# A change to a kernel

A Trainium2 kernel in raw Bass. Each change is traced through the code before it is run; then its result is given, and at the end why.

## The inputs

From the reference program:

~~~python
D_MODEL = 1024
BATCH = 1
SEQ = 256
DEPTH = 2
HEAD_DIM = 64
N_Q_HEADS = 8
N_KV_HEADS = 2
GQA_GROUP = N_Q_HEADS // N_KV_HEADS
ATTN_WIDTH = N_Q_HEADS * HEAD_DIM
KV_WIDTH = N_KV_HEADS * HEAD_DIM
WINDOW = 128
BLOCK = 128
CONV_WIDTH = D_MODEL - ATTN_WIDTH
CONV_KERNEL = 31
IN_PROJ_WIDTH = ATTN_WIDTH + 2 * KV_WIDTH + 2 * CONV_WIDTH
D_FF_DENSE = 2816
N_EXPERTS = 8
TOP_K = 2
D_FF_EXPERT = 3584
N_DENSE = (DEPTH + 1) // 2
N_MOE = DEPTH // 2
NORM_EPS = 1e-6
kernel_name = "hybrid_swa_sink_conformer_moe"
_drawn_inputs = setup_inputs
def setup_inputs(seed: int = 0) -> dict:
    key = jax.random.key(seed)
    ks = jax.random.split(key, 24)
    f32 = jnp.float32
    nrm = lambda k, shape, scale: jax.random.normal(k, shape, f32) * scale
    return {
        "x": nrm(ks[0], (BATCH, SEQ, D_MODEL), 1.0),
        "attn_norm_g": 1.0 + nrm(ks[1], (DEPTH, D_MODEL), 0.02),
        "w_in": nrm(ks[2], (DEPTH, D_MODEL, IN_PROJ_WIDTH), D_MODEL ** -0.5),
        "q_norm_g": 1.0 + nrm(ks[3], (DEPTH, HEAD_DIM), 0.02),
        "k_norm_g": 1.0 + nrm(ks[4], (DEPTH, HEAD_DIM), 0.02),
        "sinks": nrm(ks[5], (DEPTH, N_Q_HEADS), 0.5),
        "conv_w": nrm(ks[6], (DEPTH, CONV_KERNEL, CONV_WIDTH), CONV_KERNEL ** -0.5),
        "conv_b": nrm(ks[7], (DEPTH, CONV_WIDTH), 0.02),
        "conv_ln_g": 1.0 + nrm(ks[8], (DEPTH, CONV_WIDTH), 0.02),
        "conv_ln_b": nrm(ks[9], (DEPTH, CONV_WIDTH), 0.02),
        "w_out": nrm(ks[10], (DEPTH, D_MODEL, D_MODEL), D_MODEL ** -0.5),
        "ffn_norm_g": 1.0 + nrm(ks[11], (DEPTH, D_MODEL), 0.02),
        "dense_w_gate": nrm(ks[12], (N_DENSE, D_MODEL, D_FF_DENSE), D_MODEL ** -0.5),
        "dense_w_up": nrm(ks[13], (N_DENSE, D_MODEL, D_FF_DENSE), D_MODEL ** -0.5),
        "dense_w_down": nrm(ks[14], (N_DENSE, D_FF_DENSE, D_MODEL), D_FF_DENSE ** -0.5),
        "w_router": nrm(ks[15], (N_MOE, D_MODEL, N_EXPERTS), D_MODEL ** -0.5),
        "moe_w_gate": nrm(ks[16], (N_MOE, N_EXPERTS, D_MODEL, D_FF_EXPERT), D_MODEL ** -0.5),
        "moe_w_up": nrm(ks[17], (N_MOE, N_EXPERTS, D_MODEL, D_FF_EXPERT), D_MODEL ** -0.5),
        "moe_w_down": nrm(ks[18], (N_MOE, N_EXPERTS, D_FF_EXPERT, D_MODEL), D_FF_EXPERT ** -0.5),
    }
def setup_inputs(seed=0):
    import zlib
    import numpy as np
    out = dict(_drawn_inputs(seed))
    spreads = {}
    factors = {'q_norm_g': 3.058, 'k_norm_g': 5.324, 'sinks': 2.879}
    for name, (base, spread) in spreads.items():
        noise = np.random.default_rng([zlib.crc32(name.encode()), seed]).standard_normal(out[name].shape)
        drawn = base * np.exp(spread * noise) if base else spread * noise
        out[name] = __import__('jax').numpy.asarray(drawn.astype(out[name].dtype))
    for name, factor in factors.items():
        out[name] = (out[name] * factor).astype(out[name].dtype)
    return out
~~~

## The kernel

This version passes the check below. Parts that the changes do not touch are left out, as marked.

~~~python
from contextlib import ExitStack
import concourse.bass as bass
from concourse import mybir
F32 = mybir.dt.float32
F32R = mybir.dt.float32r
I32 = mybir.dt.int32
BF16 = mybir.dt.bfloat16
ALU = mybir.AluOpType
ACT = mybir.ActivationFunctionType
AX = mybir.AxisListType
P = 128
WINDOW = 128
# ... lines 13 to 15 left out
TERMS = ((0, 0), (0, 1), (1, 0))
def hybrid_trunk(nc, x, attn_norm_g, w_in, q_norm_g, k_norm_g, sinks, conv_w, conv_b, conv_ln_g,
                 conv_ln_b, w_out, ffn_norm_g, dense_w_gate, dense_w_up, dense_w_down,
                 w_router, moe_w_gate, moe_w_up, moe_w_down, out):
    _, S, D = x.shape
    L, _, IN_W = w_in.shape
    HD = q_norm_g.shape[1]
    NH = sinks.shape[1]
    TAPS, CW = conv_w.shape[1], conv_w.shape[2]
    AW = NH * HD
    KVW = (IN_W - AW - 2 * CW) // 2
    NKV = KVW // HD
    DFF = dense_w_gate.shape[2]
    NE, EFF = moe_w_gate.shape[1], moe_w_gate.shape[3]
# ... lines 30 to 47 left out
    assert NB == 2 and KC == 8 and CC == 4 and HD == 64 and NKV == 2 and NH == 8 and L == 2
    FRONT_SLOTS = 11
    DG = DFF // 256
    EG = EFF // 512
# ... lines 52 to 54 left out
    PAIR = 6 * 2 * EG
    S_OVER = S_MOE + NE * EG * 6
    OVER = 6 * EG
    def at(i, per, const):
        return const if i is None else i * per + const
    with ExitStack() as ctx:
# ... lines 61 to 81 left out
        ident = sb("ident", [P, P])
# ... lines 83 to 141 left out
        ps = ctx.enter_context(nc.psum_tensor("ps", [P, 8, 512], F32))
# ... lines 143 to 151 left out
        LAST_STEP = (NE - 1) * EG
# ... lines 153 to 187 left out
        prod_t = work_a[:, 2560:3072]
# ... lines 189 to 215 left out
        w_low_done = sem("w_low_done")
# ... lines 217 to 264 left out
        act_turned = sem("act_turned")
# ... lines 266 to 334 left out
        def overflow_passes(eng, n_passes, one_pass, at_end=None):
            with eng.If(n_passes > 0):
# ... lines 337 to 341 left out
                if at_end is not None:
# ... lines 343 to 351 left out
        def shifted_copy(half, j, g):
            start = 2 * half * PITCH + j
            return (hrep[half][QUAD * j:QUAD * (j + 1), g, :],
# ... lines 355 to 357 left out
        def _(sp):
            def load(s, src, k, i=None, per=0):
                if s >= RAW_RING:
                    sp.wait_ge(w_low_done, at(i, per, s - RAW_RING + 1))
                if i is not None:
                    sp.sem_inc(slot_claimed, 1)
                sp.dma_start(raw_slot(s, k), src).then_inc(landed[s % RAW_RING], 16)
            def front(l):
                b = S_FRONT[l]
                def channels(half, m):
                    col = (VAL, GATE)[m] + half * CW // 2
                    load(b + CHANNEL_SLOT[half, m], w_in_v[l, :, :, col:col + CW // 2], 8)
# ... lines 370 to 393 left out
            def replicate_second(l):
# ... lines 395 to 397 left out
                for n, (first, end) in enumerate(SECOND):
# ... lines 399 to 404 left out
            def gate_up(s, e, g, i, per, half=(0, 1)):
                for n in half:
                    v = (eg_v, eu_v)[n]
                    for j in range(2):
                        load(s + 2 * n + j, v[e, :, 4 * j:4 * j + 4, 512 * g:512 * g + 512], 4, i, per)
            def down(s, e, g, i, per):
                for j in range(2):
                    load(s + j, ed_v[e, :, 4 * g + 2 * j:4 * g + 2 * j + 2, :], 2, i, per)
            def expert_steps(s, experts, following, i, per):
                groups = [(e, g) for e in experts for g in range(EG)]
                for n, (e, g) in enumerate(groups):
                    after = groups[n + 1] if n + 1 < len(groups) else following
                    if after is not None:
                        gate_up(s + 6 * n, *after, i, per)
                    down(s + 6 * n + (4 if after is not None else 0), e, g, i, per)
            def bcast(ap):
                return ap.partition_broadcast(P)
            def constants():
                for r, v in enumerate((conv_b, conv_ln_g, conv_ln_b)):
                    sp.dma_start(vec_rows[L * CC * r:L * CC * (r + 1), :], v.rearrange("l (c p) -> (l c) p", p=P)).then_inc(consts_loaded, 16)
                for r in range(2):
                    for n, g in enumerate((q_norm_g, k_norm_g)):
                        sp.dma_start(vec_rows[VEC + n * L:VEC + (n + 1) * L, r * HD:(r + 1) * HD], g).then_inc(consts_loaded, 16)
# ... lines 428 to 440 left out
            gate_up(S_MOE, 0, 0, None, 0, (0,))
            replicate_second(1)
            gate_up(S_MOE, 0, 0, None, 0, (1,))
            def one_pass(e, m):
                gate_up(S_OVER, e, 0, m, OVER)
# ... lines 446 to 448 left out
            for n, (hf, t) in enumerate(((0, 0), (0, 1), (1, 0), (1, 1))):
                sp.wait_ge(combined, 5 + n)
                sp.dma_start(out_v[:, t, hf * 512:(hf + 1) * 512], xr[:, t, hf * 512:(hf + 1) * 512]).then_inc(out_stored, 16)
            sp.wait_ge(out_stored, 16 * 2 * NB)
        @block.gpsimd
        def _(pool):
            pool.sem_inc(y_free, 1)
            pool.memset(ident[:, :], 0.0).then_inc(ident_ready, 1)
            pool.wait_ge(ident_ready, 1)
            pool.affine_select(out=ident[:, :], in_=ident[:, :], compare_op=ALU.not_equal, fill=1.0, base=0,
# ... lines 459 to 599 left out
            def fetch_rows(rows, done, fetched):
                for n, (b, r) in enumerate(ROWS):
# ... lines 602 to 616 left out
        def _(act):
            def high(s, i=None, per=0):
                act.wait_ge(landed[s % RAW_RING], at(i, per // RAW_RING * 16, 16 * (s // RAW_RING + 1)))
                if s >= PART_RING:
                    act.wait_ge(w_used, at(i, per, s - PART_RING + 1))
# ... lines 622 to 629 left out
            def opening():
                def high_part(s, n):
                    part = slice(n * SLOT // 4, (n + 1) * SLOT // 4)
# ... lines 633 to 697 left out
            def front(l):
# ... lines 699 to 707 left out
                def gate(half):
                    act.wait_ge(gate_scaled, 2 * l + half + 1)
                    act.activation(sig[half], sig[half], ACT.Sigmoid).then_inc(sig_done, 1)
# ... lines 711 to 727 left out
                act.activation(qkr[:, :], qkss[:, :], ACT.Sqrt, scale=1.0 / HD, bias=eps_t[:, :]).then_inc(qk_rms_done, 1)
# ... lines 729 to 779 left out
            def gather_high(i, per, e):
                for j in range(2):
                    act.wait_ge(gathered, at(i, 2 * per, 2 * e + j + 1))
                    act.activation(xg[0][:, 4 * j:4 * j + 4, e % 2, :], ps[:, (3, 6)[j], :].rearrange("p (k c) -> p k c", k=4), ACT.Copy).then_inc(xg_high_done, 1)
            def act_copy(n, k, i, per_n):
                act.wait_ge(act_turned, at(i, per_n, n + k + 1))
                act.activation(act_part[0][:, k % 2, :], ps[:, 2, :], ACT.Copy).then_inc(act_high_done, 1)
            def expert_steps(s, n, e, experts, following, i, pers):
                per_s, per_n, per_e = pers
                for k in range(experts * EG):
                    last = k == experts * EG - 1 and not following
                    t = s + 6 * k
                    if not last:
                        high(t + 2, i, per_s)
                    first = i is None and k == 0
                    if not first and (not last or i is not None):
                        act_copy(n, k, i, per_n)
                    if not last:
                        high(t + 3, i, per_s)
                        if first:
                            act_copy(n, k, i, per_n)
                        act.wait_ge(w_used, at(i, per_s, t + 2))
                        act.activation(silu_t, ps[:, 0, :], ACT.Silu).then_inc(silu_done, 1)
                        high(t + 4, i, per_s)
                        high(t + 5, i, per_s)
                        if k % EG == GATHER_AT and (k // EG + 1 < experts or following):
                            gather_high(i, per_e, e + k // EG + 1)
                        high(t + 6, i, per_s)
                        if i is None and k == experts * EG - 2:
                            act_copy(n, k + 1, i, per_n)
                        high(t + 7, i, per_s)
                    if i is None and k == LAST_STEP:
                        act.wait_ge(slot_turned, 1)
                        act.activation(slot_of[:, :, :], ps[:, 3, 0:NB * P].rearrange("p (b t) -> p b t", b=NB), ACT.Copy).then_inc(slot_copied, 1)
                    if i is None and last:
                        for hf in range(2):
                            act.wait_ge(y_half, hf + 1)
                            act.activation(y_part[0][:, hf * 512:(hf + 1) * 512], ps[:, 4 + hf, :], ACT.Copy).then_inc(y_high_done, 1)
                    elif k % EG == EG - 1:
                        x_ = e + k // EG
                        act.wait_ge(w_used, at(i, per_s, t + (2 if last else 6)))
                        act.wait_ge(y_free, at(i, per_e, x_ + 1))
                        act.activation(y_sb, ps[:, 4:6, :].rearrange("p a n -> p (a n)"), ACT.Copy).then_inc(y_copied, 1)
            for n, g in enumerate((attn_norm_g, ffn_norm_g)):
# ... lines 824 to 837 left out
            act.activation(act_part[0][:, 0, :], prod_t, ACT.Copy).then_inc(act_high_done, 1)
            high(b + 4)
            for f in range(DG - 1):
# ... lines 841 to 847 left out
                act.activation(act_part[0][:, 1 - u, :], prod_t, ACT.Copy).then_inc(act_high_done, 1)
# ... lines 849 to 855 left out
            for n, k in enumerate(BY_BANK):
# ... lines 857 to 869 left out
            def one_pass(e, m):
# ... lines 871 to 878 left out
                expert_steps(S_OVER + 4, NE * EG, NE, 1, False, m, (OVER, EG, 1))
            overflow_passes(act, passes_in_all(act), one_pass)
        @block.vector
        def _(dve):
# ... lines 883 to 887 left out
            def low(s, i=None, per=0):
                dve.wait_ge(w_high_done, at(i, per, s + 1))
                r, q = s % RAW_RING, s % PART_RING
                dve.tensor_tensor(w_part[1][:, q, :], raw[:, r, :], w_part[0][:, q, :], ALU.subtract).then_inc(w_low_done, 1)
            def low_half(s, n):
                dve.wait_ge(w_high_done, s + 1)
                part = slice(n * SLOT // 2, (n + 1) * SLOT // 2)
# ... lines 895 to 901 left out
            def spread(q):
                for b in range(NB):
                    dve.wait_ge(rms_done, 2 * q + b + 1)
                    link(dve.reciprocal(rstd[:, q, b:b + 1], rms[:, q, b:b + 1]))
                    dve.tensor_scalar(diag[:, b, :], ident[:, :], rstd[:, q, b:b + 1], None, ALU.mult).then_inc(diag_done, 1)
# ... lines 907 to 913 left out
            HALVES = [(b, slice(h * D // 2, (h + 1) * D // 2)) for b in range(NB) for h in range(2)]
# ... lines 915 to 926 left out
            def opening():
                dve.wait_ge(gain_spread, 1)
                dve.tensor_copy(gcols[:, :], ps[:, 6, 0:2 * L * KC]).then_inc(gain_ready, 1)
                def low_part(s, n):
                    part = slice(n * SLOT // 4, (n + 1) * SLOT // 4)
# ... lines 932 to 993 left out
            def front(l):
# ... lines 995 to 1000 left out
                def scale_val(half):
                    dve.wait_ge(w_used, b + CHANNEL_SLOT[half, 0] + 1)
                    dve.wait_ge(rstd_copied, 2 * l + 1)
                    by_row_rstd(hpad[:, 2 * half:2 * half + 2, PAD:PAD + S], ps[:, 4 + half, :].rearrange("p (c t) -> p c t", c=2)).then_inc(val_scaled, 1)
                def scale_gate(half):
                    dve.wait_ge(w_used, b + CHANNEL_SLOT[half, 1] + 1)
                    by_row_rstd(sig[half], ps[:, 6 + half, :].rearrange("p (c t) -> p c t", c=2)).then_inc(gate_scaled, 1)
                def glu(half):
                    dve.wait_ge(val_scaled, 2 * l + half + 1)
                    dve.wait_ge(sig_done, 2 * l + half + 1)
                    dve.tensor_tensor(hpad[:, 2 * half:2 * half + 2, PAD:PAD + S], hpad[:, 2 * half:2 * half + 2, PAD:PAD + S],
                                      sig[half], ALU.mult).then_inc(glu_done, 1)
# ... lines 1013 to 1016 left out
                if l == 0:
# ... lines 1018 to 1020 left out
                    dve.tensor_scalar(qkg[:, 0, :], ps[:, 3, L * P + VEC:L * P + VEC + L], HD ** -0.5, None, ALU.mult).then_inc(prm_ready, 1)
# ... lines 1022 to 1028 left out
                dve.tensor_reduce(qkss_b[:, :, 0:NH], q_sq.rearrange("p b (h d) -> p b h d", d=HD), AX.X, ALU.add).then_inc(qk_ss_done, 1)
                low(b + 7)
                dve.wait_ge(qk_sq_done, 4 * l + 4)
                dve.tensor_reduce(qkss_b[:, :, NH:], k_sq.rearrange("p b (h d) -> p b h d", d=HD), AX.X, ALU.add).then_inc(qk_ss_done, 1)
# ... lines 1033 to 1035 left out
                kr = qkr_b[:, :, NH:].unsqueeze(3).to_broadcast([P, NB, NKV, HD])
                k_ps = ps[:, 2, :].rearrange("p (b m d) -> p b m d", b=NB, d=HD)[:, :, 0:NKV, :]
                for r in range(2):
                    dve.tensor_tensor(kdup[:, :, :, r, :], k_ps, kr, ALU.mult).then_inc(qk_ready, 1)
                dve.tensor_tensor(q_n.rearrange("p b (h d) -> p b h d", d=HD), ps[:, 0:2, :].rearrange("p b (h d) -> p b h d", d=HD),
                                  qkr_b[:, :, 0:NH].unsqueeze(3).to_broadcast([P, NB, NH, HD]), ALU.mult).then_inc(qk_ready, 1)
# ... lines 1042 to 1108 left out
            def first_low():
                for n, k in enumerate(BY_BANK):
# ... lines 1111 to 1122 left out
            def combine(n, fetched):
                b, r = ROWS[n]
                dve.wait_ge(fetched, 16 * (n + 1))
                if fetched is late_fetched or n:
                    dve.wait_ge(combined, n + (8 if fetched is late_fetched else 0))
                dve.scalar_tensor_tensor(out=xr[:, b, :], in0=xrows[:, :], scalar=top_w[:, r, b:b + 1],
                                         in1=xr[:, b, :], op0=ALU.mult, op1=ALU.add).then_inc(combined, 1)
            def gather_low(i, per, e):
                for j in range(2):
                    dve.wait_ge(xg_high_done, at(i, 2 * per, 2 * e + j + 1))
# ... lines 1133 to 1135 left out
            def y_low(hf):
                dve.wait_ge(y_high_done, hf + 1)
                dve.tensor_tensor(y_part[1][:, hf * 512:(hf + 1) * 512], ps[:, 4 + hf, :],
                                  y_part[0][:, hf * 512:(hf + 1) * 512], ALU.subtract).then_inc(y_low_done, 1)
            def add_scattered(hf, b):
                dve.wait_ge(scattered, 2 * hf + b + 1)
                dve.scalar_tensor_tensor(out=xr[:, b, hf * 512:(hf + 1) * 512], in0=ps[:, 2 * hf + b, :], scalar=last_w[:, b:b + 1],
                                         in1=xr[:, b, hf * 512:(hf + 1) * 512], op0=ALU.mult, op1=ALU.add).then_inc(combined, 1)
# ... lines 1144 to 1146 left out
            def expert_steps(s, n, e, experts, following, i, pers):
                per_s, per_n, per_e = pers
                for k in range(experts * EG):
                    last = k == experts * EG - 1 and not following
                    t = s + 6 * k
                    if not last:
                        low(t + 2, i, per_s)
                    first = i is None and k == 0
                    if first:
                        low(t + 3, i, per_s)
                    if not last or i is not None:
                        act_low(n, k, i, per_n)
                    if last and i is None:
# ... lines 1160 to 1169 left out
                    if not first:
                        low(t + 3, i, per_s)
                    low(t + 4, i, per_s)
                    low(t + 5, i, per_s)
                    if k % EG == GATHER_AT and (k // EG + 1 < experts or following):
                        gather_low(i, per_e, e + k // EG + 1)
                    dve.wait_ge(w_used, at(i, per_s, t + 4))
                    dve.wait_ge(silu_done, at(i, per_n, DG + n + k + 2))
                    dve.tensor_tensor(prod_t, ps[:, 1, :], silu_t, ALU.mult).then_inc(prod_done, 1)
                    low(t + 6, i, per_s)
                    if i is None and k == experts * EG - 2:
                        act_low(n, k + 1, i, per_n)
                    low(t + 7, i, per_s)
                    if i is None and k % EG == GATHER_AT - 1 and k // EG + 1 < experts:
                        scale_fetched(e + k // EG + 1)
                    if i is None and 0 < k - GATHER_AT <= 2 * NB:
                        scale_rows(k - GATHER_AT - 1)
                    if i is None and k == LAST_STEP:
                        weigh()
                    if i is None and 0 < k - LAST_STEP <= 2 * NB:
# ... lines 1190 to 1199 left out
            dve.tensor_reduce(mask[:, :], ident[:, :].rearrange("p (j c) -> p c j", c=QUAD), AX.X, ALU.add).then_inc(prm_ready, 1)
            front(0)
            b = S_DENSE
            low(b)
            norm(1, b + 1)
            dve.wait_ge(w_used, b + 1)
            dve.wait_ge(rstd_copied, 2)
            by_row_rstd(silu_t.rearrange("p (f t) -> p f t", f=2), ps[:, 4, :].rearrange("p (f t) -> p f t", f=2)).then_inc(dense_scaled, 1)
            low(b + 3)
            dve.wait_ge(w_used, b + 2)
            dve.wait_ge(silu_done, 1)
            dve.tensor_tensor(prod_t, ps[:, 5, :], silu_t, ALU.mult).then_inc(prod_done, 1)
            dve.wait_ge(act_high_done, 1)
            dve.tensor_tensor(act_part[1][:, 0, :], prod_t, act_part[0][:, 0, :], ALU.subtract).then_inc(act_low_done, 1)
            low(b + 4)
            for f in range(DG - 1):
                u = f % 2
                t = b + 2 + 3 * f
                dve.wait_ge(w_used, t + 1)
                dve.wait_ge(act_low_done, f + 1)
                both_parts(silu_t, 0).then_inc(gate_taken, 1)
                dve.wait_ge(gate_taken, f + 1)
                by_row_rstd(silu_t.rearrange("p (f t) -> p f t", f=2), silu_t.rearrange("p (f t) -> p f t", f=2)).then_inc(dense_scaled, 1)
                low(t + 3)
                dve.wait_ge(w_used, t + 2)
                both_parts(prod_t, 2).then_inc(up_taken, 1)
                dve.wait_ge(up_taken, f + 1)
                dve.wait_ge(silu_done, f + 2)
                dve.tensor_tensor(prod_t, prod_t, silu_t, ALU.mult).then_inc(prod_done, 1)
                low(t + 4)
                dve.wait_ge(act_high_done, f + 2)
                dve.tensor_tensor(act_part[1][:, 1 - u, :], prod_t, act_part[0][:, 1 - u, :], ALU.subtract).then_inc(act_low_done, 1)
                if f < DG - 2:
                    low(t + 5)
            front(1)
            low(S_MOE)
            norm_for_routing()
            route()
            low(S_MOE + 2)
            first_low()
            low(S_MOE + 3)
            low(S_MOE + 4)
            low(S_MOE + 5)
            dve.wait_ge(w_used, S_MOE + 4)
            dve.wait_ge(silu_done, DG + 1)
            dve.tensor_tensor(prod_t, ps[:, 1, :], silu_t, ALU.mult).then_inc(prod_done, 1)
            n_passes = expert_steps(S_MOE + 4, 0, 0, NE, False, None, (0, 0, 0))
            def one_pass(e, m):
                dve.tensor_scalar(pos[:, :, :], possel[:, :, :], -float(P), None, ALU.add).then_inc(shifted, 1)
                dve.wait_ge(shifted, m + 1)
                for b in range(NB):
                    dve.tensor_tensor(onehot[:, b], iota_c[:, :].unsqueeze(1).to_broadcast([P, NE, P]),
                                      pos[:, b, :].unsqueeze(2).to_broadcast([P, NE, P]), ALU.is_equal).then_inc(onehot_done, 1)
                for j in range(3):
                    low(S_OVER + j, m, OVER)
                gather_low(m, 1, NE)
                low(S_OVER + 3, m, OVER)
                low(S_OVER + 4, m, OVER)
                dve.wait_ge(w_used, at(m, OVER, S_OVER + 4))
                dve.wait_ge(silu_done, at(m, EG, DG + NE * EG + 1))
                dve.tensor_tensor(prod_t, ps[:, 1, :], silu_t, ALU.mult).then_inc(prod_done, 1)
                low(S_OVER + 5, m, OVER)
                expert_steps(S_OVER + 4, NE * EG, NE, 1, False, m, (OVER, EG, 1))
            def late_rows():
                for n in range(2 * NB):
                    combine(n, late_fetched)
            overflow_passes(dve, n_passes, one_pass, late_rows)
        @block.tensor
        def _(pe):
            def mm(out_, lhsT, rhs, start, stop=False):
                return pe.matmul(out_, lhsT, rhs, start=start, stop=stop, skip_group_check=True)
            def terms(out_, tokens, tidx, weights, widx, start, stop, weights_move=True):
                for n, (a, w) in enumerate(TERMS):
                    x_ = tokens[a][tidx]
                    w_ = weights[w][widx]
# ... lines 1275 to 1280 stand in the diff
            def order(j):
                if j == 3:
                    return [(t, k, hf) for t in range(NB) for hf in range(2) for k in range(2)]
                return [(t, k, hf) for k in range(2) for t in range(NB) for hf in range(2)]
            def turn(b, ks):
                for j in ks:
                    for bank in range(2):
                        for k in (4 * j + bank, 4 * j + bank + 2):
                            last = pe.transpose(turned(k)[:, b * P:(b + 1) * P], xr[:, b, k * P:(k + 1) * P], ident[:, :])
                        if b == NB - 1:
                            last.then_inc(h_turned, 1)
            def turn_early(q):
                for n in range(3):
                    pe.wait_ge(x_added, 4 * (q - 1) + n + 1)
                    turn(n // 2, (n % 2,))
            def turn_rest(q):
                pe.wait_ge(x_added, 4 * (q - 1) + 4)
                turn(1, (1,))
            def spread_rstd(q):
                pe.wait_ge(diag_done, NB * (q + 1))
                for b in range(NB):
                    last = mm(ps[:, 7 if q == 1 else 2, b * P:(b + 1) * P], ones[:, :], diag[:, b, :], True, True)
                last.then_inc(rstd_spread, 1)
            def first_slots(q, s, outs):
                for m in range(2):
                    w = [part_slot(n, s + m, 8) for n in range(2)]
                    for ks in (range(KC // 2), range(KC // 2, KC)):
                        if ks.start and (q or m):
                            pe.wait_ge(w_low_done, s + m + 1)
                        elif m == 1 and q:
                            pe.wait_ge(second_half_low, q + 1)
                        elif q:
                            pe.wait_ge(w_low_done, s + 1)
                        for k in ks:
                            if q and m == 0 and k == 2:
                                turn_rest(q)
                            if m == 0:
                                pe.wait_ge(hT_low_done, KC * q + k + 1)
                            if q == 0 and m == 0 and k in (0, 2, 4):
                                pe.wait_ge(half_low_done, k // 2 + 1)
                            if q == 0 and m == 0 and k == 6:
                                pe.wait_ge(w_low_done, 1)
                            if q == 0 and m == 1 and k == 0:
                                pe.wait_ge(half_low_done, 4)
                            if q == 0 and m == 1 and k == 2:
                                pe.wait_ge(second_half_low, 1)
                            for c in range(2):
                                last = terms(outs[m][:, c * S:(c + 1) * S], hT, (slice(None), k, slice(None)), w, (slice(None), k, slice(c * P, (c + 1) * P)),
                                             k == 0 and c == 0, k == KC - 1, weights_move=False)
                        if q and m == 1 and not ks.start:
                            spread_rstd(q)
                    last.then_inc(w_used, 1)
            def front(l):
                b = S_FRONT[l]
                def columns(half, m, c, ks):
                    w = slot(b + CHANNEL_SLOT[half, m], 8)
                    o = ps[:, 4 + 2 * m + half, c * S:(c + 1) * S]
                    for k in ks:
                        last = terms(o, hT, (slice(None), k, slice(None)), w, (slice(None), k, slice(c * P, (c + 1) * P)),
                                     k == 0 and c == 0, k == KC - 1, weights_move=False)
                    return last
                first_slots(2 * l, b, [ps[:, 4 + 2 * m, :] for m in range(2)])
                columns(1, 0, 0, range(KC))
                if l == 0:
                    spread_rstd(0)
                columns(1, 0, 1, range(KC)).then_inc(w_used, 1)
                if l == 0:
                    pe.wait_ge(consts_loaded, CONST_LOADS)
                    pe.wait_ge(taps_loaded, 16 * L * TG)
                    for m in range(L):
                        pe.transpose(ps[:, 3, m * P:(m + 1) * P], tap_rows[:, m, :], ident[:, :])
                    pe.transpose(ps[:, 3, L * P:L * P + VEC + 2 * L], vec_rows, ident[0:VEC + 2 * L, 0:VEC + 2 * L]).then_inc(prm_turned, 1)
                for j in range(2):
                    w = slot(b + Q_SLOT + j, 4)
                    for k in range(4):
                        for t in range(NB):
                            last = terms(ps[:, t, :], hT, (slice(None), 4 * j + k, slice(t * P, (t + 1) * P)), w, (slice(None), k, slice(None)),
# ... lines 1358 to 1360 left out
                for k in range(8):
                    for t in range(NB):
                        last = terms(ps[:, 2, t * 2 * KVW:(t + 1) * 2 * KVW], hT, (slice(None), k, slice(t * P, (t + 1) * P)), w, (slice(None), k, slice(None)),
# ... lines 1364 to 1370 left out
                for t in range(NB):
                    for g in range(NKV):
                        last = pe.transpose(ps[:, 3, g * S + t * P:g * S + (t + 1) * P], kdup[:, t, g].rearrange("p r d -> p (r d)"), ident[:, :])
                last.then_inc(qk_turned, 1)
                pe.wait_ge(qk_ready, 3 * l + 3)
                for t in range(NB):
                    for j in range(HP):
                        last = pe.transpose(ps[:, j // 2, (j % 2) * S + t * P:(j % 2) * S + (t + 1) * P], q_n[:, t, j * P:(j + 1) * P], ident[:, :])
# ... lines 1379 to 1382 left out
                for t in range(NB):
# ... lines 1384 to 1387 left out
                    for h in range(NH):
                        r, m = h % 2, head_place(h)
                        o = ps[:, T1_BANK[m // per_bank] if t else 2 + m // per_bank, (m % per_bank) * n:(m % per_bank + 1) * n]
                        last = mm(o, qT[r * HD:(r + 1) * HD, h // 2, t * P:(t + 1) * P], kT[r * HD:(r + 1) * HD, h // (NH // NKV), 0:n], True, True)
                    last.then_inc(scored, 1)
                def conv_chunk(c):
                    if c == 0:
                        pe.wait_ge(first_replicated, 16 * 16 * (l + 1))
                    if c == 2:
                        for n, (first, end) in enumerate(SECOND):
                            pe.wait_ge(second_replicated[n], 16 * (end - first) * (l + 1))
                    pe.wait_ge(wconv_built, CC * l + c + 1)
                    for i in range(TG):
                        for g in range(4):
                            last = mm(ps[QUAD * g:QUAD * (g + 1), CONV_BANK + c // 2, c % 2 * S:(c % 2 + 1) * S], wconv[c][:, i, g, :],
                                      hrep[c // 2][:, g, c % 2 * PITCH + 4 * i:c % 2 * PITCH + 4 * i + S], i == 0, i == TG - 1)
                    last.then_inc(conv_done, 1)
                def turn_probs(m):
                    t, kb = ((0, 0), (1, 0), (1, 1))[m]
                    pe.wait_ge(probs_done, NB * l + t + 1)
                    for h in range(NH):
                        last = pe.transpose(ps[:, PROB_BANK[m] + h // 4, (h % 4) * P:(h % 4 + 1) * P], scores[t][:, h, kb * P:(kb + 1) * P], ident[:, :])
                    last.then_inc(p_turned, 1)
                def attend(t):
                    pe.wait_ge(pT_done, 3 * l + (1, 3)[t])
                    for g in range(NKV):
                        for r in range(2):
                            h0 = g * (NH // NKV) + r
                            o = ps[r * HD:(r + 1) * HD, 0, 2 * g * P:(2 * g + 2) * P]
                            for kb in range(t + 1):
                                last = mm(o, v_sb[:, kb, g * HD:(g + 1) * HD], pT[:, t + kb, h0:h0 + 3:2, :], kb == 0, kb == t)
# ... lines 1419 to 1428 left out
                mm(ps[:, 1, 0:S], mean_w[:, :], ln_total[0], True, True).then_inc(ln_sum, 1)
                def project(j, blocks=range(NB)):
                    w = slot(b + OUT_SLOT + j, 2)
                    for t, k, hf in order(j):
                        if t not in blocks:
                            continue
                        if j == 3 and (t, k, hf) == (1, 0, 1):
                            turn_early(2 * l + 1)
                        last = terms(ps[:, 4 + 2 * t + hf, :], cat, (slice(None), 2 * j + k, slice(t * P, (t + 1) * P)), w, (slice(None), k, slice(hf * 512, (hf + 1) * 512)),
                                     j == 0 and k == 0, j == 3 and k == 1)
                        if j == 3 and k == 1 and (t, hf) != (1, 1):
                            last.then_inc(half_projected, 1)
                    if NB - 1 in blocks:
                        last.then_inc(w_used, 1)
                pe.wait_ge(conv_copied, CC * (l + 1))
                pe.wait_ge(cat_low_done, 4 * l + 1)
                project(0, (0,))
                attend(1)
                pe.wait_ge(ln_added, 2 * l + 2)
                mm(ps[:, 1, S:2 * S], mean_w[:, :], ln_total[1], True, True).then_inc(ln_sum, 1)
                project(1, (0,))
                pe.wait_ge(cat_low_done, 4 * l + 2)
                project(0, (1,))
                project(1, (1,))
                pe.wait_ge(cat_low_done, 4 * l + 3)
                project(2)
                pe.wait_ge(cat_low_done, 4 * l + 4)
                project(3)
            def dense_gate_up(s, n):
                for m in range(2):
                    w = slot(s + m, 8)
                    if n:
                        pe.wait_ge((gate_taken, up_taken)[m], n)
                    for f in range(2):
                        cols = slice(f * P, (f + 1) * P)
                        for k in range(KC):
                            mm(ps[:, 2 * m + f, :], w[0][:, k, cols], hT_pair[:, k, :, :], k == 0)
                        for k in range(KC):
                            last = mm(ps[:, 2 * m + f, 0:S], w[1][:, k, cols], hT[0][:, k, :], False, k == KC - 1)
                    last.then_inc(w_used, 1)
            def dense_down(s, u, start, stop):
                w = slot(s, 2)
                a = [t[:, u, :].rearrange("p (f t) -> p f t", f=2) for t in act_part]
                for t, f, hf in order(3 if stop else 0):
                    if stop and (t, f, hf) == (1, 0, 1):
                        turn_early(2)
                    last = terms(ps[:, 4 + 2 * t + hf, :], a, (slice(None), f, slice(t * P, (t + 1) * P)), w, (slice(None), f, slice(hf * 512, (hf + 1) * 512)),
                                 start and f == 0, stop and f == 1)
                    if stop and f == 1 and (t, hf) != (1, 1):
                        last.then_inc(half_projected, 1)
                last.then_inc(w_used, 1)
            def gather_first(b, ns):
                pe.wait_ge(onehot_done, b + 1)
                for n in ns:
                    for k in (4 * (n // 2) + n % 2, 4 * (n // 2) + n % 2 + 2):
                        last = mm(first_rows(k), xr[:, b, k * P:(k + 1) * P], onehot[:, b, 0, :], k % 4 < 2 and b == 0, b == 1)
                    if b == NB - 1:
                        last.then_inc(first_gathered, 1)
            def gather(i, per, e, e_reg):
                for j in range(2):
                    for k in range(4):
                        for b in range(NB):
                            last = mm(ps[:, (3, 6)[j], k * P:(k + 1) * P], h_td[:, b, (4 * j + k) * P:(4 * j + k + 1) * P],
                                      onehot[:, b, e_reg, :], k == 0 and b == 0, b == 1)
                    last.then_inc(gathered, 1)
            def turn_rows(i, per, e):
                pe.wait_ge(rows_scaled, at(i, per, e))
                for j in range(2):
                    for k in range(4):
                        last = pe.transpose(ps[:, (3, 6)[j], k * P:(k + 1) * P], xrows[:, (4 * j + k) * P:(4 * j + k + 1) * P], ident[:, :])
                    last.then_inc(gathered, 1)
            def arriving_rows(j, w):
                for a, ns in ((0, range(2)), (1, range(1))):
                    for m in range(4):
                        k = BY_BANK[4 * j + m] - 4 * j
                        pe.wait_ge((first_high_done, first_low_done)[a], 4 * j + m + 1)
                        for n in ns:
                            last = mm(ps[:, 0, :], xg[a][:, 4 * j + k, 0, :], w[n][:, k, :], (a, j, m, n) == (0, 0, 0, 0), (a, j, m) == (1, 1, 3))
                return last
            def gate_up(s, r, i, per, arriving=False, ms=range(2)):
                for m in ms:
                    for j in range(2):
                        w = slot(s + 2 * m + j, 4, i, per)
                        if arriving and m == 0:
                            last = arriving_rows(j, w)
                            last.then_inc(w_used, 1)
                            continue
                        for k in range(4):
                            last = terms(ps[:, m, :], xg, (slice(None), 4 * j + k, r, slice(None)), w, (slice(None), k, slice(None)),
                                         j == 0 and k == 0, j == 1 and k == 3)
                        last.then_inc(w_used, 1)
            def turn_act():
                for f in range(4):
                    last = pe.transpose(ps[:, 2, f * P:(f + 1) * P], prod_t[:, f * P:(f + 1) * P], ident[:, :])
                last.then_inc(act_turned, 1)
            def down_and_scatter(t, a):
                def scatter(hf, b, part):
                    return mm(ps[:, 2 * hf + b, :], slot_of[:, b, :], y_part[part][:, hf * 512:(hf + 1) * 512], part == 0, part == 1)
                pe.wait_ge(slot_copied, 1)
                for j in range(2):
                    w = slot(t + j, 2)
                    for hf in range(2):
                        for f in range(2):
                            last = terms(ps[:, 4 + hf, :], a, (slice(None), 2 * j + f, slice(None)), w, (slice(None), f, slice(hf * 512, (hf + 1) * 512)),
                                         False, j == 1 and f == 1)
                        if j == 1:
                            last.then_inc(y_half, 1)
                pe.wait_ge(y_high_done, 1)
                scatter(0, 0, 0)
                pe.wait_ge(y_low_done, 1)
                scatter(0, 0, 1).then_inc(scattered, 1)
                scatter(0, 1, 0)
                scatter(0, 1, 1).then_inc(scattered, 1)
                pe.wait_ge(y_high_done, 2)
                for b in range(NB):
                    scatter(1, b, 0)
                n_passes = passes_in_all(pe)
                pe.wait_ge(y_low_done, 2)
                for b in range(NB):
                    scatter(1, b, 1).then_inc(scattered, 1)
                pe.sem_inc(w_used, 2)
                pe.sem_inc(y_copied, 1)
                return n_passes
            def expert_steps(s, n, e, experts, following, i, pers):
                per_s, per_n, per_e = pers
                for k in range(experts * EG):
                    last_step = k == experts * EG - 1 and not following
                    t = s + 6 * k
                    if not last_step and (i is not None or k):
                        pe.wait_ge(silu_done, at(i, per_n, DG + n + k + 1))
                        pe.wait_ge(prod_done, at(i, per_n, DG + n + k + 1))
                        nxt = (k + 1) // EG
                        if k % EG == EG - 1:
                            pe.wait_ge(xg_low_done, at(i, 2 * per_e, 2 * (e + nxt + 1)))
                        gate_up(t, (e + nxt) % 2, i, per_s)
                        if i is None and k == LAST_STEP:
                            pe.wait_ge(last_onehot, NB)
                            for b in range(NB):
                                last = pe.transpose(ps[:, 3, b * P:(b + 1) * P], onehot[:, b, NE - 1], ident[:, :])
                            last.then_inc(slot_turned, 1)
                        if k % EG == GATHER_AT and (k // EG + 1 < experts or following):
                            turn_rows(i, per_e, e + k // EG + 1)
                    pe.wait_ge(act_low_done, at(i, per_n, DG + n + k + 1))
                    if k % EG == 0:
                        pe.wait_ge(y_copied, at(i, per_e, e + k // EG + 1))
                    a = [p_[:, k % 2, :].rearrange("p (f c) -> p f c", f=4) for p_ in act_part]
                    if last_step and i is None:
                        return down_and_scatter(t, a)
                    mid = i is None and k == experts * EG - 2
                    for j in range(2):
                        w = slot(t + (0 if last_step else 4) + j, 2, i, per_s)
                        if j == 1 and mid:
# ... lines 1581 to 1589 stand in the diff
                        turn_act()
            def idle(n):
                for _ in range(n):
                    mm(ps[:, 7, 0:2 * P], ones[:, :], ones[:, :].unsqueeze(1).to_broadcast([P, 2, P]), True, True)
            pe.wait_ge(dve_consts, 3)
            idle(4)
            pe.wait_ge(ident_ready, 2)
            pe.wait_ge(dve_consts, DVE_CONSTS)
            def turn_half(j, banks):
                pe.wait_ge(x_loaded[j], 16)
                for bank in banks:
                    for b in range(NB):
                        for k in (4 * j + bank, 4 * j + bank + 2):
                            last = pe.transpose(turned(k)[:, b * P:(b + 1) * P], xr[:, b, k * P:(k + 1) * P], ident[:, :])
                    last.then_inc(h_turned, 1)
            turn_half(0, (0,))
            pe.wait_ge(gain_rows_loaded, 32)
            pe.transpose(ps[:, 6, 0:2 * L * KC], gain_rows, ident[0:2 * L * KC, 0:2 * L * KC]).then_inc(gain_spread, 1)
            turn_half(0, (1,))
            turn_half(1, range(2))
            front(0)
            b = S_DENSE
            first_slots(1, b, [ps[:, 4 + m, :] for m in range(2)])
            for f in range(DG - 1):
                dense_gate_up(b + 2 + 3 * f, f)
                pe.wait_ge(act_low_done, f + 1)
                if f == 0:
                    pe.wait_ge(rstd_copied, 2)
                    for bank in range(4, 8):
                        mm(ps[:, bank, 0:P], zero_r[:, :], zero_r[:, :], True)
                dense_down(b + 4 + 3 * f, f % 2, False, False)
            pe.wait_ge(act_low_done, DG)
            dense_down(S_FRONT[1] - 1, 0, False, True)
            front(1)
            def fill(n, bank):
                for _ in range(n):
                    mm(ps[:, bank, :], zero_r[:, :], w_part[0][:, S_MOE % PART_RING, 0:512], True, True)
            def router(i, rows):
                for g in range(4):
                    last = mm(ps[QUAD * g:QUAD * (g + 1), 4, 0:rows], wr[:, 4 * i + g, :], hT_plain[:, 4 * i + g, 0:rows], i == 0, i == 1)
                return last
            pe.wait_ge(router_scaled, 1)
            pe.wait_ge(w_low_done, S_MOE + 1)
            pe.wait_ge(hT_plain_done, 2)
            router(0, S)
            pe.wait_ge(hT_plain_done, 4)
            router(1, P).then_inc(routed, 1)
            turn_rest(3)
            pe.wait_ge(lgT_ready, 1)
            mm(ps[:, 0, 0:NE], lgT[:, 0:P], mask[:, 0:NE], True, True).then_inc(summed, 1)
            mm(ps[:, 5, 0:NE], lgT[:, P:S], mask[:, 0:NE], True)
            pe.wait_ge(hT_plain_done, 6)
            for k in range(4, KC):
                last = mm(ps[:, 5, 0:NE], hT_plain[:, k, P:S], wr[:, k, 0:NE], False, k == KC - 1)
            last.then_inc(summed, 1)
            fill(3, 7)
            pe.wait_ge(pool_consts, 12)
            pe.wait_ge(rank_tiles, 1)
            pe.wait_ge(sel_done, 1)
            mm(ps[:, 4, 0:NE], tri[:, :], sel[:, 0, :], True, True).then_inc(counted, 1)
            fill(3, 7)
            gather_first(0, range(2))
            pe.wait_ge(sel_done, 2)
            mm(ps[:, 7, 0:NE], tri[:, :], sel[:, 1, :], True)
            mm(ps[:, 7, 0:NE], ones_b[:, :], sel[:, 0, :], False, True)
            mm(ps[:, 7, NE:2 * NE], ones_b[:, :], sel[:, 0, :], False)
            mm(ps[:, 7, NE:2 * NE], ones_b[:, :], sel[:, 1, :], False, True).then_inc(counted, 1)
            gather_first(0, range(2, 4))
            gather_first(1, range(4))
            pe.sem_inc(gathered, 2)
            gate_up(S_MOE, 0, None, 0, arriving=True)
            pe.wait_ge(silu_done, DG + 1)
            gate_up(S_MOE + 4, 0, None, 0, ms=(0,))
            pe.wait_ge(prod_done, DG + 1)
            turn_act()
            gate_up(S_MOE + 4, 0, None, 0, ms=(1,))
            n_passes = expert_steps(S_MOE + 4, 0, 0, NE, False, None, (0, 0, 0))
            def one_pass(e, m):
# ... lines 1668 to 1670 left out
                pe.wait_ge(silu_done, at(m, EG, DG + NE * EG))
                pe.wait_ge(prod_done, at(m, EG, DG + NE * EG))
                pe.wait_ge(xg_low_done, at(m, 2, 2 * (NE + 1)))
                gate_up(S_OVER, 0, m, OVER)
                pe.wait_ge(prod_done, at(m, EG, DG + NE * EG + 1))
                turn_act()
                expert_steps(S_OVER + 4, NE * EG, NE, 1, False, m, (OVER, EG, 1))
# ... lines 1678 to 1694 left out
~~~

## The check

Each version is built for the chip and then run in the instruction-level simulator with its race detector on. The run must end, and the outputs must be finite and agree with the reference within bounds. A version can fail by a data race, a semaphore race, a deadlock, NaN or inf, wrong values, a read of memory that it has not written, or a refusal by the build. The simulator fills memory that was never written with NaN and refuses most reads of bytes that still belong to an earlier tile.

## Change 1, to the kernel above

~~~diff
--- before.py
+++ after.py
@@ -1275,6 +1275,13 @@
                     lhsT, rhs = (x_, w_) if weights_move else (w_, x_)
                     last = mm(out_, lhsT, rhs, start and n == 0, stop and n == 2)
                 return last
+            def row_halves(outs, tokens, tidxs, weights, widxs, start, stop):
+                half = [slice(h * HD, (h + 1) * HD) for h in range(2)]
+                for n, (a, w) in enumerate(TERMS):
+                    for o, h in ((0, 0), (1, 1), (0, 1), (1, 0)):
+                        last = mm(outs[o], tokens[a][tidxs[o]][half[h]], weights[w][widxs[o]][half[h]],
+                                  start and n == 0 and o == h, stop and n == 2 and o != h)
+                return last
             def slot(s, k, i=None, per=0):
                 pe.wait_ge(w_low_done, at(i, per, s + 1))
                 return [part_slot(0, s, k), part_slot(1, s, k)]
@@ -1581,9 +1588,9 @@
                             pe.wait_ge(prod_done, at(i, per_n, DG + n + k + 2))
                             turn_act()
                         for f in range(2):
-                            for hf in range(2):
-                                last = terms(ps[:, 4 + hf, :], a, (slice(None), 2 * j + f, slice(None)), w, (slice(None), f, slice(hf * 512, (hf + 1) * 512)),
-                                             k % EG == 0 and j == 0 and f == 0, k % EG == EG - 1 and j == 1 and f == 1)
+                            last = row_halves([ps[:, 4 + hf, :] for hf in range(2)], a, [(slice(None), 2 * j + f, slice(None))] * 2,
+                                              w, [(slice(None), f, slice(hf * 512, (hf + 1) * 512)) for hf in range(2)],
+                                              k % EG == 0 and j == 0 and f == 0, k % EG == EG - 1 and j == 1 and f == 1)
                         last.then_inc(w_used, 1)
                     if not last_step and not mid:
                         pe.wait_ge(prod_done, at(i, per_n, DG + n + k + 2))
~~~

### Trace

1. The diff in order.
 - Hunk 1 adds the helper `row_halves`. `half` is partitions 0:64 and 64:128 (HD = 64). For each of the three `TERMS` it issues four matmuls into `outs[0]` and `outs[1]`, with K = 64 each. It adds no semaphore.
 - Hunk 2 replaces, in `expert_steps` on the tensor queue, the two `terms` calls (`hf` = 0, 1) by one `row_halves` call. It touches PSUM banks 4 and 5, `act_part`, the weight slots and the `last` that carries `w_used`.

2. Shapes. `a` holds views `[128, 4, 128]`. Index `(slice(None), 2*j+f, slice(None))` gives `[128, 128]`, and `[half[h]]` cuts dim 0 to 64 partitions starting at 0 or 64. The weight view `part_slot(.., 2)` indexed with `(slice(None), f, slice(hf*512, (hf+1)*512))` gives `[128, 512]`, then `[64, 512]`. The output is `[128, 512]` fp32, exactly one bank. Both operands of a matmul start at the same partition, 0 or 64. `qT[r * HD:(r + 1) * HD, ...]` in the scoring code has the same form. The operand dtypes are set in left-out lines and the diff does not alter them. No refusal is visible.

3. Does the sum stay whole? Old: for each bank, over n, sum over 128 rows of `tokens[a]·weights[w]`. New: for bank 4, (o,h) = (0,0) and (0,1); for bank 5, (1,1) and (1,0). Each n covers both row halves of both banks, so 12 matmuls replace 6 and the products are the same. Only fp32 addition order differs.

4. Start flags. For k % 8-style first steps (k % EG == 0, EG = 3584/512 = 7), j = 0, f = 0, the order is:
 - n = 0, (0,0): bank 4, start True.
 - n = 0, (1,1): bank 5, start True.
 - n = 0, (0,1): bank 4, start False.
 - n = 0, (1,0): bank 5, start False.
 Each bank has one start, on its first matmul. The output covers all 128 partitions and 512 columns, so every bit is cleared and set once. The later writes accumulate. At f = 1, at j = 1 and at k = 1..6 start is False. Stop at k % 7 == 6, j = 1, f = 1, n = 2 falls on (0,1) and (1,0), the last writers of banks 4 and 5. The values would be right if the writes are serial.

5. The final step of the experts, k = 55 with `i is None`, returns through `down_and_scatter`, which still uses `terms` with start False in banks 4 and 5. Its predecessors, k = 49..54, opened the group through `row_halves`. The accumulation continues properly, because a full-K matmul uses every row and accumulates onto set bits.

6. Does `last.then_inc(w_used, 1)` cover all reads? `last` is n = 2, (1,0), on row half 0. The matmul before it, (0,1), is on row half 1. The Trainium skill (the TensorE page, packing small matmuls) states that MATMULs start and end in program order and that one increment on the last-issued one is sound. So the slot is not released early, and `y_sb` or the next `low` sees finished work. That question closes.

7. Readiness on entry. `slot(...)` waits `w_low_done` before either half is read, and `pe.wait_ge(act_low_done, at(i, per_n, DG + n + k + 1))` covers both parts of `act_part`. For k % EG == 0, `y_copied` covers the reuse of banks 4 and 5 against the ScalarE copy. None of these waits was removed. At `mid`, `turn_act()` stays ahead of the j = 1 matmuls and writes bank 2. No cross-engine access changed.

8. Next the PE against itself. A K = 64 operand at partition 0 occupies row groups 0-1, at partition 64 row groups 2-3, so these are two row tiles of the array. The Trainium skill (PSUM page, bank collisions) says that different row tiles may not access the same PSUM bank at the same time, that the ISA cannot restrict it, and that software must synchronise them. It reports error 1004 for two TensorE writes from different row tiles of one tiling mode into one bank × quadrant, at 4 or more fp32 columns per matmul. The old `terms` used K = 128 and had a single row tile, so the rule never applied there.

9. Run the order with tile and bank, n = 0:
 - M0: tile 0, bank 4.
 - M1: tile 1, bank 5.
 - M2: tile 1, bank 4.
 - M3: tile 0, bank 5.
 - M4 (n = 1, (0,0)): tile 0, bank 4.
 - M5: tile 1, bank 5.
 Adjacent pairs M0/M1 and M2/M3 use distinct banks. M0 and M2 write all of bank 4 from different tiles, as do M2 and M4; M1 and M3, then M3 and M5, do so in bank 5.

10. What separates M0 from M2? M2 shares tile 1 with M1, so it starts streaming after M1. M1 starts about 4 ns after M0 and all stream 512 columns. By that timing M0 ends just before M1 and hence before M2 writes. Ordered starts and ends alone allow overlap of M0 with M2; M1's occupation of tile 1 is what keeps them apart. No semaphore stands between them, and no full-height matmul either. The alternating order is thus a timing argument with a margin of a few nanoseconds, not a wait.

11. The contrast with the only visible row-tiled code: scoring uses `r, m = h % 2, head_place(h)` and picks the bank from `m // per_bank`. `head_place` is left out, so whether it keeps one row half per bank cannot be read here.

12. At the seams: f = 0 ends with tile 1/bank 4 then tile 0/bank 5, and f = 1 begins with tile 0/bank 4. M10 (tile 1, bank 4) and the next M0' (tile 0, bank 4) have M11 between them on tile 0. It is the same pattern, repeated in k = 0 of expert 0, in middle steps such as k = 27, and up to k = 54.

13. Weighing. Shapes, flags, sums, waits and counts close. Deadlock is unlikely, as no semaphore changed. The remaining fault is two row tiles writing banks 4 and 5 with queue order only. It arises at the first down projection, k = 0, j = 0, f = 0, M0 against M2, on every run. A detector that requires ordering between row tiles in one bank would report it as a PSUM conflict; one that goes by start and end times might let the staggered order through. The forecast is a data race, with a pass as the main alternative.

Verdict before the run: it fails with a data race (chance of passing: 40 in 100).

### Result

The version failed with a data race.

~~~text
PsumBankConflict: PSUM bank conflict (core 0): PE WRITE(ps) and the earlier PE WRITE(ps) both use PSUM bank 4, partitions 0-31, and nothing orders them: the earlier instruction is PE instruction #2380 and engine PE is only synchronized with PE instructions through #2355. PSUM collision: two Tensor Engine matmuls from different row tiles (stationary operands at SBUF partitions 0 and 64, tiling mode 64x128) write the same PSUM bank quadrant (partitions 0-127 and 0-127) without ordering. The PE array runs different row tiles of one tiling mode concurrently; on trn2 this is NRT error 1004 (PSUM_COLLISION) at 4 or more fp32 columns per matmul and silently wrong sums at 1-2 columns.
Prior Instruction I-8421 :  PE Matmult wait:S[w_low_done]>=64 out=[dt.float32@ps_set+2048:[[4096, 128], [1, 512]]] in=[dt.float32r@w_high_set:[[6144, 64], [1, 512]], dt.float32r@act_both_set:[[2288, 64], [1, 128]]] start_tensor_calc=True stop_tensor_calc=False tile_size=(64, 128) tile_position=(0, 0) 
Current Instruction I-8423 :  PE Matmult out=[dt.float32@ps_set+2048:[[4096, 128], [1, 512]]] in=[dt.float32r@w_high_set+393216:[[6144, 64], [1, 512]], dt.float32r@act_both_set+146432:[[2288, 64], [1, 128]]] start_tensor_calc=False stop_tensor_calc=False tile_size=(64, 128) tile_position=(64, 0) 
~~~

## Trying a fix

Steps 8 to 10 found it: I-8421 (position (0, 0)) and I-8423 (position (64, 0)) are M0 and M2 in bank 4, unordered because PE is synchronised only through #2355, before #2380. Each change of row half within banks 4 and 5 needs a completion wait.

~~~diff
--- before.py
+++ after.py
@@ -215,4 +215,5 @@
         w_high_done = sem("w_high_done")
         w_low_done = sem("w_low_done")
+        halves_met = sem("halves_met")
         w_used = sem("w_used")
         pool_consts = sem("pool_consts")
@@ -1276,10 +1277,15 @@
                     last = mm(out_, lhsT, rhs, start and n == 0, stop and n == 2)
                 return last
-            def row_halves(outs, tokens, tidxs, weights, widxs, start, stop):
+            def row_halves(outs, tokens, tidxs, weights, widxs, start, stop, swapped, met):
                 half = [slice(h * HD, (h + 1) * HD) for h in range(2)]
-                for n, (a, w) in enumerate(TERMS):
-                    for o, h in ((0, 0), (1, 1), (0, 1), (1, 0)):
-                        last = mm(outs[o], tokens[a][tidxs[o]][half[h]], weights[w][widxs[o]][half[h]],
-                                  start and n == 0 and o == h, stop and n == 2 and o != h)
+                for p in range(2):
+                    if p:
+                        last.then_inc(halves_met, 1)
+                        pe.wait_ge(halves_met, met)
+                    for n, (a, w) in enumerate(TERMS):
+                        for o in range(2):
+                            h = (o + p + swapped) % 2
+                            last = mm(outs[o], tokens[a][tidxs[o]][half[h]], weights[w][widxs[o]][half[h]],
+                                      start and n == 0 and p == 0, stop and n == 2 and p == 1)
                 return last
             def slot(s, k, i=None, per=0):
@@ -1591,5 +1597,6 @@
                             last = row_halves([ps[:, 4 + hf, :] for hf in range(2)], a, [(slice(None), 2 * j + f, slice(None))] * 2,
                                               w, [(slice(None), f, slice(hf * 512, (hf + 1) * 512)) for hf in range(2)],
-                                              k % EG == 0 and j == 0 and f == 0, k % EG == EG - 1 and j == 1 and f == 1)
+                                              k % EG == 0 and j == 0 and f == 0, k % EG == EG - 1 and j == 1 and f == 1,
+                                              f, at(i, 4 * per_n, 4 * (n + k - (0 if i is None else 1)) + 2 * j + f + 1))
                         last.then_inc(w_used, 1)
                     if not last_step and not mid:
~~~

Each call finishes one pairing of halves and banks, waits, then swaps. `f` reverses the pairing, so the next call starts with the pairing just used and needs no wait at the seam. The counts reach 220 in 55 main steps, then grow by 28 per overflow pass. New risks are one more semaphore, the overflow count, and left-out lines that may limit either. A pass is likely. Chance of passing: 85 in 100.

The patched version passed the check.

The run confirms the patch cures the fault: between the two pairings in a call, a wait orders both banks, while tiles in different banks may still overlap within a pairing. It gives up overlap across each swap. The count of 220 follows from printed lines; whether this run took an overflow pass, and so tested the 28 per pass, is not shown. The patched version was not run on a chip.

## Why change 1 failed

The deciding rule is in the Trainium skill (the PSUM page's bank collisions): different row tiles must not write one bank at the same time, and software must order them. Program order of starts and ends is not that ordering. The old `terms` call used all 128 rows, so no such pair arose. A chip is exposed to error 1004; whether this staggered order really overlaps there was not measured.

The trace in hindsight. Steps 8 and 9 decided it. Step 4's "k % 8-style first steps" is false: the test is `k % EG == 0` and the period is 7. Step 11's "the only visible row-tiled code" holds only for code that uses more than one row tile: the `gain_rows` transpose takes `ident[0:2 * L * KC, ...]`, 32 rows, and so is a partial-height operation too. Step 10's "M0 ends just before M1 and hence before M2 writes" was a timing guess, which the runs leave open for the chip. The first result settles step 13's doubt: the checker asks for ordering and did not let the stagger through. Step 11 rightly left the scoring order open, since `head_place` is not printed.

To carry over. When a matmul is split into row tiles, list the row tile, the tiling mode, the PSUM bank and the quadrants written for each matmul, and look for something that orders every pair of writes from different row tiles of one tiling mode to one bank and quadrant, whether or not they accumulate. Alternating two banks on the tensor queue does not supply that ordering.
